# Sharing the low-half split of the normalised input between Vector and GpSimd, and rebalancing one-hot row building for the weight table between Vector and Scalar

A Trainium2 kernel in raw Bass, reviewed for correctness before it was run.

## The reference

~~~python
import math
import jax, jax.numpy as jnp
from jax import lax
import numpy as np
D_MODEL = 2048
BATCH = 1
SEQ = 256
DEPTH = 1
N_META = 16
GRID_W = 64
DA_HEADS = 8
DA_HEAD_DIM = 64
DA_V_DIM = 2 * DA_HEAD_DIM
DA_Q_BLOCK = 128
DA_QK_W = DA_HEADS * 2 * DA_HEAD_DIM
DA_V_W = DA_HEADS * DA_V_DIM
NA_HEADS = 16
NA_HEAD_DIM = 64
NA_W = NA_HEADS * NA_HEAD_DIM
NA_WIN_H = 8
NA_WIN_W = 16
IN_SPLITS = (DA_QK_W, DA_QK_W, DA_V_W, NA_W, NA_W, NA_W, D_MODEL, D_MODEL)
IN_COLS = sum(IN_SPLITS)
PEER_HEADS = 8
PEER_N_KEYS = 128
PEER_N_EXPERTS = PEER_N_KEYS * PEER_N_KEYS
PEER_KEY_DIM = 256
PEER_TOPK = 16
PEER_CHUNK = 128
EPS = 1e-6
kernel_name = "hybrid_diffattn_natten_peer_block"
def rms_norm(x, g):
    xf = x.astype(jnp.float32)
    y = xf * lax.rsqrt(jnp.mean(xf * xf, axis=-1, keepdims=True) + EPS)
    return (y * g.astype(jnp.float32)).astype(x.dtype)
def alibi_slopes(n_heads):
    return jnp.asarray(2.0 ** (-8.0 * np.arange(1, n_heads + 1) / n_heads), dtype=jnp.float32)
def diff_attention(q, k, v, lam, slopes):
    B, L, H = q.shape[0], q.shape[1], q.shape[2]
    scale = DA_HEAD_DIM ** -0.5
    kpos = jnp.arange(L, dtype=jnp.float32)
    def attend(q_blk, qpos):
        s = jnp.einsum('bqhcd,bkhcd->bchqk', q_blk, k).astype(jnp.float32) * scale
        bias = -slopes[:, None, None] * jnp.abs(qpos[:, None] - kpos[None, :])[None]
        p = jax.nn.softmax(s + bias, axis=-1)
        a = p[:, 0] - lam * p[:, 1]
        return jnp.einsum('bhqk,bkhe->bqhe', a.astype(v.dtype), v)
    meta_out = attend(q[:, :N_META], jnp.arange(N_META, dtype=jnp.float32))
    n_real = L - N_META
    nb = n_real // DA_Q_BLOCK
    q_real = q[:, N_META:].reshape(B, nb, DA_Q_BLOCK, H, 2, DA_HEAD_DIM).transpose(1, 0, 2, 3, 4, 5)
    qpos_real = (N_META + jnp.arange(n_real, dtype=jnp.float32)).reshape(nb, DA_Q_BLOCK)
    real_out = lax.map(lambda args: attend(args[0], args[1]), (q_real, qpos_real))
    real_out = real_out.transpose(1, 0, 2, 3, 4).reshape(B, n_real, H, DA_V_DIM)
    return jnp.concatenate([meta_out, real_out], axis=1)
def neighbourhood_attention(q, k, v, rpb):
    B, L, H, dh = q.shape
    n_real = L - N_META
    rows = n_real // GRID_W
    kh = min(NA_WIN_H, rows)
    kw = NA_WIN_W
    scale = dh ** -0.5
    qm, km, vm = q[:, :N_META], k[:, :N_META], v[:, :N_META]
    sm = jnp.einsum('bqhd,bmhd->bhqm', qm, km).astype(jnp.float32) * scale
    meta_out = jnp.einsum('bhqm,bmhd->bqhd', jax.nn.softmax(sm, axis=-1).astype(v.dtype), vm)
    qg = q[:, N_META:].reshape(B, rows, GRID_W, H, dh)
    kg = k[:, N_META:].reshape(B, rows, GRID_W, H, dh)
    vg = v[:, N_META:].reshape(B, rows, GRID_W, H, dh)
    cols = jnp.arange(GRID_W)
    col_start = jnp.clip(cols - kw // 2, 0, GRID_W - kw)
    col_idx = col_start[:, None] + jnp.arange(kw)[None, :]
    dc_idx = col_idx - cols[:, None] + (NA_WIN_W - 1)
    def attend_row(args):
        q_row, r = args
        r0 = jnp.clip(r - kh // 2, 0, rows - kh)
        k_rows = lax.dynamic_slice_in_dim(kg, r0, kh, axis=1)
        v_rows = lax.dynamic_slice_in_dim(vg, r0, kh, axis=1)
        k_nb = k_rows[:, :, col_idx]
        v_nb = v_rows[:, :, col_idx]
        s_win = jnp.einsum('bqhd,bjqwhd->bhqjw', q_row, k_nb).astype(jnp.float32) * scale
        dr_idx = r0 + jnp.arange(kh) - r + (NA_WIN_H - 1)
        bias = rpb[:, dr_idx[None, :, None], dc_idx[:, None, :]]
        s_win = s_win + bias.astype(jnp.float32)[None]
        s_meta = jnp.einsum('bqhd,bmhd->bhqm', q_row, km).astype(jnp.float32) * scale
        s = jnp.concatenate([s_win.reshape(B, H, GRID_W, kh * kw), s_meta], axis=-1)
        p = jax.nn.softmax(s, axis=-1).astype(v.dtype)
        p_win = p[..., :kh * kw].reshape(B, H, GRID_W, kh, kw)
        p_meta = p[..., kh * kw:]
        return (jnp.einsum('bhqjw,bjqwhd->bqhd', p_win, v_nb)
                + jnp.einsum('bhqm,bmhd->bqhd', p_meta, vm))
    out = lax.map(attend_row, (qg.transpose(1, 0, 2, 3, 4), jnp.arange(rows)))
    out = out.transpose(1, 0, 2, 3, 4).reshape(B, n_real, H, dh)
    return jnp.concatenate([meta_out, out], axis=1)
def peer_ffn(x, w_query, sub_keys, expert_u, expert_v):
    B, L, D = x.shape
    T = B * L
    n_chunks = -(-T // PEER_CHUNK)
    pad = n_chunks * PEER_CHUNK - T
    xt = jnp.pad(x.reshape(T, D), ((0, pad), (0, 0))).reshape(n_chunks, PEER_CHUNK, D)
    def chunk(xc):
        q = (xc @ w_query).reshape(PEER_CHUNK, PEER_HEADS, 2, PEER_KEY_DIM // 2)
        s = jnp.einsum('chpk,pnk->chpn', q, sub_keys).astype(jnp.float32)
        s1, i1 = lax.top_k(s[:, :, 0], PEER_TOPK)
        s2, i2 = lax.top_k(s[:, :, 1], PEER_TOPK)
        cand = (s1[..., :, None] + s2[..., None, :]).reshape(PEER_CHUNK, PEER_HEADS, PEER_TOPK * PEER_TOPK)
        sc, ci = lax.top_k(cand, PEER_TOPK)
        e = (jnp.take_along_axis(i1, ci // PEER_TOPK, axis=-1) * PEER_N_KEYS
             + jnp.take_along_axis(i2, ci % PEER_TOPK, axis=-1))
        g = jax.nn.softmax(sc, axis=-1)
        u = expert_u[e]
        v = expert_v[e]
        a = jax.nn.gelu(jnp.einsum('cd,chkd->chk', xc, u).astype(jnp.float32))
        return jnp.einsum('chk,chkd->cd', (g * a).astype(xc.dtype), v)
    out = lax.map(chunk, xt).reshape(n_chunks * PEER_CHUNK, D)[:T]
    return out.reshape(B, L, D)
def setup_inputs(seed: int = 0) -> dict:
    key = jax.random.key(seed)
    ks = jax.random.split(key, 24)
    f32 = jnp.float32
    nrm = lambda k, shape, s: jax.random.normal(k, shape, f32) * s
    gain = lambda k, shape: 1.0 + 0.01 * jax.random.normal(k, shape, f32)
    return {
        'x': nrm(ks[0], (BATCH, SEQ, D_MODEL), 1.0),
        'meta_tokens': nrm(ks[1], (N_META, D_MODEL), 1.0),
        'norm1_g': gain(ks[2], (DEPTH, D_MODEL)),
        'w_in': nrm(ks[3], (DEPTH, D_MODEL, IN_COLS), D_MODEL ** -0.5),
        'da_q_norm_g': gain(ks[4], (DEPTH, DA_HEAD_DIM)),
        'da_k_norm_g': gain(ks[5], (DEPTH, DA_HEAD_DIM)),
        'lambda_q1': nrm(ks[6], (DEPTH, DA_HEAD_DIM), 0.1),
        'lambda_k1': nrm(ks[7], (DEPTH, DA_HEAD_DIM), 0.1),
        'lambda_q2': nrm(ks[8], (DEPTH, DA_HEAD_DIM), 0.1),
        'lambda_k2': nrm(ks[9], (DEPTH, DA_HEAD_DIM), 0.1),
        'da_out_norm_g': gain(ks[10], (DEPTH, DA_V_DIM)),
        'na_q_norm_g': gain(ks[11], (DEPTH, NA_HEAD_DIM)),
        'na_k_norm_g': gain(ks[12], (DEPTH, NA_HEAD_DIM)),
        'na_rpb': nrm(ks[13], (DEPTH, NA_HEADS, 2 * NA_WIN_H - 1, 2 * NA_WIN_W - 1), 0.1),
        'w_branch_da': nrm(ks[14], (DEPTH, DA_V_W, D_MODEL), DA_V_W ** -0.5),
        'w_branch_na': nrm(ks[15], (DEPTH, NA_W, D_MODEL), NA_W ** -0.5),
        'w_out': nrm(ks[16], (DEPTH, D_MODEL, D_MODEL), D_MODEL ** -0.5),
        'norm2_g': gain(ks[17], (DEPTH, D_MODEL)),
        'peer_w_query': nrm(ks[18], (DEPTH, D_MODEL, PEER_HEADS * PEER_KEY_DIM), D_MODEL ** -0.5),
        'peer_sub_keys': nrm(ks[19], (DEPTH, 2, PEER_N_KEYS, PEER_KEY_DIM // 2), (PEER_KEY_DIM // 2) ** -0.5),
        'peer_u': nrm(ks[20], (DEPTH, PEER_N_EXPERTS, D_MODEL), D_MODEL ** -0.5),
        'peer_v': nrm(ks[21], (DEPTH, PEER_N_EXPERTS, D_MODEL), 0.5),
    }
def reference(x, meta_tokens, norm1_g, w_in, da_q_norm_g, da_k_norm_g, lambda_q1, lambda_k1,
              lambda_q2, lambda_k2, da_out_norm_g, na_q_norm_g, na_k_norm_g, na_rpb,
              w_branch_da, w_branch_na, w_out, norm2_g, peer_w_query, peer_sub_keys, peer_u, peer_v):
    B, S, D = x.shape
    L = S + N_META
    meta = jnp.broadcast_to(meta_tokens[None].astype(x.dtype), (B, N_META, D))
    h = jnp.concatenate([meta, x], axis=1)
    slopes = alibi_slopes(DA_HEADS)
    split_pts = [int(c) for c in np.cumsum(IN_SPLITS)[:-1]]
    for l in range(DEPTH):
        xn = rms_norm(h, norm1_g[l])
        proj = xn @ w_in[l]
        q_da, k_da, v_da, q_na, k_na, v_na, gate_da, gate_na = jnp.split(proj, split_pts, axis=-1)
        q_da = rms_norm(q_da.reshape(B, L, DA_HEADS, 2, DA_HEAD_DIM), da_q_norm_g[l])
        k_da = rms_norm(k_da.reshape(B, L, DA_HEADS, 2, DA_HEAD_DIM), da_k_norm_g[l])
        v_da = v_da.reshape(B, L, DA_HEADS, DA_V_DIM)
        lam_init = 0.8 - 0.6 * math.exp(-0.3 * l)
        lam = (jnp.exp(jnp.sum(lambda_q1[l].astype(jnp.float32) * lambda_k1[l].astype(jnp.float32)))
               - jnp.exp(jnp.sum(lambda_q2[l].astype(jnp.float32) * lambda_k2[l].astype(jnp.float32)))
               + lam_init)
        o_da = diff_attention(q_da, k_da, v_da, lam, slopes)
        o_da = rms_norm(o_da, da_out_norm_g[l]) * (1.0 - lam_init)
        y_da = o_da.reshape(B, L, DA_V_W) @ w_branch_da[l]
        q_na = rms_norm(q_na.reshape(B, L, NA_HEADS, NA_HEAD_DIM), na_q_norm_g[l])
        k_na = rms_norm(k_na.reshape(B, L, NA_HEADS, NA_HEAD_DIM), na_k_norm_g[l])
        v_na = v_na.reshape(B, L, NA_HEADS, NA_HEAD_DIM)
        o_na = neighbourhood_attention(q_na, k_na, v_na, na_rpb[l])
        y_na = o_na.reshape(B, L, NA_W) @ w_branch_na[l]
        mixed = jax.nn.sigmoid(gate_da) * y_da + jax.nn.sigmoid(gate_na) * y_na
        h = h + mixed @ w_out[l]
        h = h + peer_ffn(rms_norm(h, norm2_g[l]), peer_w_query[l], peer_sub_keys[l], peer_u[l], peer_v[l])
    return h[:, N_META:]
_drawn_inputs = setup_inputs
def setup_inputs(seed=0):
    import zlib
    import numpy as np
    out = dict(_drawn_inputs(seed))
    spreads = {}
    factors = {'da_q_norm_g': 3.941,
     'da_k_norm_g': 3.435,
     'lambda_k2': 4.151,
     'da_out_norm_g': 3.473,
     'na_q_norm_g': 8.0,
     'na_k_norm_g': 8.0}
    for name, (base, spread) in spreads.items():
        noise = np.random.default_rng([zlib.crc32(name.encode()), seed]).standard_normal(out[name].shape)
        drawn = base * np.exp(spread * noise) if base else spread * noise
        out[name] = __import__('jax').numpy.asarray(drawn.astype(out[name].dtype))
    for name, factor in factors.items():
        out[name] = (out[name] * factor).astype(out[name].dtype)
    return out
~~~

## The kernel before

This version passed the check below.

Parts that the change does not touch are left out, as marked.

~~~python
from contextlib import ExitStack
import numpy as np
import concourse.bass as bass
from concourse import mybir
F32 = mybir.dt.float32
F32R = mybir.dt.float32r
U32 = mybir.dt.uint32
ALU = mybir.AluOpType
ACT = mybir.ActivationFunctionType
AX = mybir.AxisListType
P = 128
D = 2048
KC = D // P
T = 256
META = 16
L = T + META
TT = T // P
HEADS = 8
DH = 64
GRID_W = 64
ROWS = T // GRID_W
RPB_H, RPB_W = 15, 31
RPB_PITCH = 128
WIN_W = 16
TOPK = 16
EPS = 1e-6
LAM_INIT = 0.2
MASKED = -1e30
LOWEST = -3.0e38
CH = 1024
RING = 4
RING_A = 5
BLOCKS_A = 10
CHUNKS_A = 2 * BLOCKS_A
BASE_B = HEADS * CHUNKS_A
BASE_C = BASE_B + 2 * KC
BASE_D = BASE_C + 2 * KC
EARLY = HEADS + 2
BASE_V = BASE_D + 2 * KC + 2 * EARLY
N_CHUNKS = BASE_D + 2 * KC + 4 * P
AHEAD = 3
G1, G2, GQD, GKD, GQN, GKN, GOD = 0, 16, 32, 33, 34, 35, 36
N_GAINS = 37
def block_kernel(nc, h_turned, gains, lambdas, alibi, na_mask, rpb, ident_d, ones_d, pair_ones_d, iota_d,
                 sub_keys, w_in, w_branch, w_out, w_query, peer_u, peer_v, out):
    ctx = ExitStack()
    with ctx:
        def sem(name):
            return ctx.enter_context(nc.semaphore(name))
# ... lines 50 to 66 left out
        cursor[0] = at_p + 10240
        iota = place("iota", [P, P], F32)
        ident = place("ident", [P, P], F32)
        ones = place("ones", [P, P], F32)
        pair_ones = place("pair_ones", [P, P], F32)
        gain = place("gain", [P, N_GAINS], F32)
        eps = place("eps", [P, 1], F32)
        one = place("one", [P, 1], F32)
        neg_lam = place("neg_lam", [P, 1], F32)
        lam_e = place("lam_e", [P, 2], F32)
# ... lines 77 to 109 left out
        sq_big = nc.alloc_sbuf_tensor_at("sq_big", [P, KC, L], F32, offset=at_w)
        xf = nc.alloc_sbuf_tensor_at("xf", [P, KC, L], F32, offset=at_w + 50176)
        cursor[0] = at_scratch
        m_hi = place("m_hi", [P, KC, T], F32R)
# ... lines 114 to 141 left out
        assert cursor[0] <= at_w + P * T * 4
        route_t = nc.alloc_sbuf_tensor_at("route_t", [P, 3, T], F32, offset=at_p)
        hot1 = nc.alloc_sbuf_tensor_at("hot1", [P, 2, 4, P], F32, offset=at_slot3)
        hot2 = nc.alloc_sbuf_tensor_at("hot2", [P, 2, 4, P], F32, offset=at_slot3 + 4096)
        hot_sq = nc.alloc_sbuf_tensor_at("hot_sq", [P, 2, P], F32, offset=at_p + 5120)
        p_hi = nc.alloc_sbuf_tensor_at("p_hi", [P, 2, T], F32R, offset=at_p)
        p_lo = nc.alloc_sbuf_tensor_at("p_lo", [P, 2, T], F32R, offset=at_p + 2048)
# ... lines 149 to 152 left out
        bank = [ctx.enter_context(nc.psum_tensor(f"bank{i}", [P, 512], F32)) for i in range(8)]
# ... lines 154 to 171 left out
        r_ready, normed = sem("r_ready"), sem("normed")
        xf_ready, x_hi_ready, x_lo_ready = sem("xf_ready"), sem("x_hi_ready"), sem("x_lo_ready")
        x_lo_pool = sem("x_lo_pool")
        vt_ready, v_turned, v_ready = sem("vt_ready"), sem("v_turned"), sem("v_ready")
        s_ready, max_ready, t_ready = sem("s_ready"), sem("max_ready"), sem("t_ready")
# ... lines 177 to 187 left out
        seeded, acc_ready = sem("seeded"), sem("acc_ready")
        hot1_ready, hot2_ready, hot2_last = sem("hot1_ready"), sem("hot2_ready"), sem("hot2_last")
        hot_sq_ready = sem("hot_sq_ready")
        table_done, table_ready, table_scaled = sem("table_done"), sem("table_ready"), sem("table_scaled")
        up_low, up_summed = sem("up_low"), sem("up_summed")
# ... lines 193 to 209 left out
        def split_hi(act, quad, slot):
            act.wait_ge(landed[slot], 16 * (quad + 1 - BASE_B // RING + BASE_B // RING_A))
            act.activation(chunk_hi[slot][:], chunk_raw[slot][:], ACT.Copy).then_inc(hi_ready, 1)
        def split_lo_at(dve, number, slot):
            dve.wait_ge(hi_ready, number + 1)
            dve.tensor_tensor(chunk_lo[slot][:], chunk_raw[slot][:], chunk_hi[slot][:].bitcast(F32),
                              ALU.subtract).then_inc(lo_ready, 1)
        def split_lo(dve, quad, slot):
            split_lo_at(dve, 4 * quad + slot, slot)
        def step(split, eng, quad, j):
            split(eng, quad + (j + AHEAD) // RING, (j + AHEAD) % RING)
        def products(pe, number, slot, outp, rhs_hi, rhs_lo, kc0, n, start, stop):
            pe.wait_ge(lo_ready, number + 1)
            for k in range(8):
                w_hi = chunk_hi[slot][:, k * P:(k + 1) * P]
                w_lo = chunk_lo[slot][:, k * P:(k + 1) * P]
                r_hi, r_lo = rhs_hi[:, kc0 + k, 0:n], rhs_lo[:, kc0 + k, 0:n]
                pe.matmul(outp, w_hi, r_lo, start=start and k == 0, stop=False)
                pe.matmul(outp, w_lo, r_hi, start=False, stop=False)
                last = pe.matmul(outp, w_hi, r_hi, start=False, stop=stop and k == 7)
            last.then_inc(chunk_used, 1)
        def choices(r, h):
            return route[:, r, :, bass.ds(h * TOPK, TOPK)]
        def low_rows(eng, g, src, n, before, done):
            eng.wait_ge(x_hi_ready, before + g + 1)
            eng.tensor_tensor(x_lo[:, 4 * g:4 * g + 4, 0:n], src[:, 4 * g:4 * g + 4, :],
                              x_hi[:, 4 * g:4 * g + 4, 0:n].bitcast(F32), ALU.subtract).then_inc(done, 1)
        QV = BASE_V // 4
        Q0 = QV - EARLY // 2
        NORMS = 5
        NORM_BLOCK = {0: 0, 1: 1, 2: 3, 3: 4}
        NORM_COLS = (T, L, T, L, T)
        block = ctx.enter_context(nc.Block())
        @block.sync
        def _(sp):
            sp.dma_start(ones[:], ones_d).then_inc(ones_in, 16)
            for g in range(4):
                sp.dma_start(h_t[:, 4 * g:4 * g + 4, :], h_turned[:, 4 * g:4 * g + 4, :]).then_inc(h_in[g], 16)
            sp.dma_start(gain[:], gains).then_inc(gain_in, 16)
            for j in range(2):
                load_chunk_a(sp, 0, j, w_in[j], first=True)
            for dst, src in ((pair_ones, pair_ones_d), (ident, ident_d), (da_bias, alibi), (iota, iota_d), (mask, na_mask)):
                sp.dma_start(dst[:], src).then_inc(const_in, 16)
            sp.dma_start(lam_v[:], lambdas).then_inc(lam_in, 16)
            for j in range(2, CHUNKS_A):
                load_chunk_a(sp, 0, j, w_in[j], first=j < RING_A)
            with sp.Fori(1, HEADS) as h:
                for j in range(CHUNKS_A):
                    load_chunk_a(sp, h, j, w_in[CHUNKS_A * h + j])
            for base, src in ((BASE_B, w_branch), (BASE_C, w_out)):
# ... lines 260 to 298 left out
        def _(pool):
            def load_rpb(h, par):
                for hh in range(2):
                    for tt in range(TT):
                        for half in range(2):
                            r = 2 * tt + half
                            src = skewed(rpb[h, hh, 7 - r, 0, GRID_W - 1:GRID_W])
                            pool.dma_start(rpb_t[half * GRID_W:(half + 1) * GRID_W, par, 2 * tt + hh, :]
                                           .rearrange("p (a b) -> p a b", a=ROWS), src).then_inc(rpb_in[par], 16)
            def skewed(first):
                return bass.AP(tensor=first.tensor, offset=first.offset,
                               ap=[[RPB_PITCH - 1, GRID_W], [GRID_W * RPB_PITCH, ROWS], [1, GRID_W]])
            def bias(h, par, rounds):
                pool.wait_ge(rpb_in[par], 128 * rounds)
                for u in range(4):
                    pool.tensor_tensor(na_bias[:, u, 0:T], rpb_t[:, par, u, :], mask[:], ALU.add) \
                        .then_inc(na_bias_ready, 1)
            pool.wait_ge(landed[1], 16)
            load_rpb(0, 0)
            load_rpb(1, 1)
            pool.wait_ge(lam_dots, 2)
            pool.wait_ge(const_in, 5 * 16)
            pool.memset(na_bias[:, :, T:L], 0.0).then_inc(na_bias_ready, 1)
            bias(0, 0, 1)
            pool.wait_ge(max_ready, 4)
            pool.tensor_scalar(da_bias[:], da_bias[:], 0.5, None, ALU.mult).then_inc(da_bias_ready, 1)
            def rest(h, par, rounds, more):
                pool.wait_ge(max_ready, 8 * h)
                bias(h, par, rounds)
                if not more:
                    return
                load_rpb(h + 1, 1 - par)
                wait_alone(pool, max_ready, 8 * h + 4)
                pool.tensor_scalar(da_bias[:], da_bias[:], 0.5, None, ALU.mult).then_inc(da_bias_ready, 1)
            with pool.Fori(0, 3) as i:
                rest(2 * i + 1, 1, i + 1, True)
                rest(2 * i + 2, 0, i + 2, True)
            rest(HEADS - 1, 1, 4, False)
            low_rows(pool, 0, x2f, T, 4, x_lo_pool)
            low_rows(pool, 2, x2f, T, 4, x_lo_pool)
            pool.wait_ge(lo_ready, BASE_D + AHEAD)
            with pool.Fori(0, HEADS // 2) as i:
                for j in range(12):
                    step(split_lo, pool, BASE_D // 4 + 3 * i, j)
            for j in range(4):
                step(split_lo, pool, QV - 1, j)
        @block.scalar
        def _(act):
            act.preload_act_table_set("natural_log_exp_and_others")
            for g in range(4):
                act.wait_ge(h_in[g], 16)
                act.activation(sq_big[:, 4 * g:4 * g + 4, :], h_t[:, 4 * g:4 * g + 4, :], ACT.Square) \
                    .then_inc(sq_ready, 1)
            split_hi_a(act, 0, 0)
            act.wait_ge(consts_set, 2)
            act.wait_ge(ms_ready, 1)
            act.activation(ln_r[:], ms[:, 0:L], ACT.Ln, scale=1.0 / D, bias=eps[:]).then_inc(ln_ready, 1)
            act.wait_ge(ln_ready, 1)
            act.activation(rstd[:], ln_r[:], ACT.Exp, scale=-0.5).then_inc(r_ready, 1)
            for g in range(4):
                act.wait_ge(xf_ready, g + 1)
                act.activation(x_hi[:, 4 * g:4 * g + 4, :], xf[:, 4 * g:4 * g + 4, :], ACT.Copy).then_inc(x_hi_ready, 1)
                if g == 1:
                    split_hi_a(act, 0, 1)
            split_hi_a(act, 0, 2)
            act.wait_ge(lam_dots, 2)
            act.activation(lam_e[:], lam_e[:], ACT.Exp).then_inc(lam_exp, 1)
            def head(h, first):
                def square(i):
                    n = NORM_COLS[i]
                    src = att if i == 4 else blk[NORM_BLOCK[i] % 2]
                    if i == 4:
                        act.wait_ge(pv_done, 3 * h + 1)
                    else:
                        act.wait_ge(chunk_used, CHUNKS_A * h + 2 * NORM_BLOCK[i] + 2)
                    act.activation(sq[:, 0:n], src[:, 0:n], ACT.Square).then_inc(sq_ready, 1)
                def rsqrt(i, width):
                    n = NORM_COLS[i]
                    act.wait_ge(ms_ready, NORMS * h + i + 2)
                    act.activation(ln_r[:, 0:n], ms[:, 0:n], ACT.Ln, scale=1.0 / width, bias=eps[:]) \
                        .then_inc(ln_ready, 1)
                    act.wait_ge(ln_ready, NORMS * h + i + 2)
                    if not (first and i == 0):
                        act.wait_ge(normed, NORMS * h + i)
                    act.activation(rstd[:, 0:n], ln_r[:, 0:n], ACT.Exp, scale=-0.5).then_inc(r_ready, 1)
                def copy_v(i):
                    act.wait_ge(chunk_used, CHUNKS_A * h + (6 if i == 0 else 12))
# ... lines 386 to 388 left out
                def exp_units(u0):
                    act.wait_ge(t_ready, 4 * h + u0 // 2 + 1)
                    buf = t_da if u0 < 4 else t_na
                    for u in (u0, u0 + 1):
                        act.activation(buf[:, u % 4, :], buf[:, u % 4, :], ACT.Exp, bias=stat_neg[:, u:u + 1],
                                       accum_out=stat_sum[:, u:u + 1]).then_inc(p_ready, 1)
                def gate(k):
                    act.wait_ge(chunk_used, CHUNKS_A * h + 14 + 2 * k)
                    if not (first and k == 0):
                        act.wait_ge(gate_ready, 4 * h + k)
                    act.activation(gate_e[:], blk[k % 2][:, 0:T], ACT.Exp, scale=-1.0).then_inc(gate_exp, 1)
                def copy_turned(i):
                    act.wait_ge(p_turned, 3 * h + i + 1)
# ... lines 402 to 434 left out
            def out_rows(i, first):
                for j in range(4):
                    if j % 2 == 1:
                        act.wait_ge(h2_ready, 2 * i + j // 2 + 1)
                        if not first:
                            act.wait_ge(sq2_used, 2 * i + j // 2 - 1)
                        act.activation(sq2[:, j // 2, :], h_t[:, 2 * i + j // 2, 0:T], ACT.Square).then_inc(sq2_ready, 1)
                    step(split_hi, act, BASE_C // 4 + i, j)
            out_rows(0, True)
            with act.Fori(1, HEADS) as i:
                out_rows(i, False)
            act.wait_ge(sq2_used, KC)
            act.activation(ln_r2[:], ms[:, 0:T], ACT.Ln, scale=1.0 / D, bias=eps[:]).then_inc(ln_ready, 1)
            act.wait_ge(ln_ready, NORMS * HEADS + 2)
            act.activation(rstd2[:], ln_r2[:], ACT.Exp, scale=-0.5).then_inc(r_ready, 1)
            for g in range(4):
                act.wait_ge(xf_ready, 4 + g + 1)
# ... lines 452 to 459 left out
            def route_head(i, r, first):
                h, base = 2 * i + r, BASE_D + 12 * i + 6 * r
                for j in range(6):
                    if j in (1, 3):
                        act.wait_ge(chunk_used, base + j + 1)
                        act.activation(q_sb[:, j // 2, :], blk[j // 2][:, 0:T], ACT.Copy).then_inc(q_ready, 1)
                    elif j == 4:
                        if not first:
                            act.wait_ge(routed, 2 * h - 2)
                        for p in range(2):
                            act.wait_ge(ps_ready, 2 * h + p + 1)
                            act.activation(s_sb[:, r, p::2, :], sc[p][:, 0:T].rearrange("p (a b) -> p a b", a=TT), ACT.Copy) \
                                .then_inc(ssb_ready, 1)
                    elif j == 5:
                        gelu_early(h, base + 6)
                    step(split_hi, act, BASE_D // 4 + 3 * i, 6 * r + j)
            route_head(0, 0, True)
            route_head(0, 1, True)
            with act.Fori(1, HEADS // 2) as i:
                route_head(i, 0, False)
                route_head(i, 1, False)
            for j in range(4):
                if j % 2 == 1:
                    gelu_early(HEADS + j // 2, BASE_V - 4 + j + 1)
                step(split_hi, act, QV - 1, j)
            act.wait_ge(route_ready, HEADS)
            act.activation(route[:, 2, :, :], route[:, 2, :, :], ACT.Exp).then_inc(g_exp_ready, 1)
            act.preload_act_table_set("gelu_apprx_tanh_and_others")
            for r in range(2):
                act.wait_ge(route_turned, r + 1)
                act.activation(route_t[:, r, :], turned[r], ACT.Copy).then_inc(route_t_ready, 1)
            def hot2_last_rows(i, par, first=False):
                if not first:
                    act.wait_ge(hot2_last, i)
                for k in range(2):
                    act.activation(hot_sq[:, k, :], iota[:], ACT.Square, scale=-1.0,
                                   bias=route_t[:, 1, bass.ds(4 * i + 2 + k, 1)]).then_inc(hot_sq_ready, 1)
                act.wait_ge(hot_sq_ready, 2 * i + 2)
                act.activation(hot2[:, par, 2:4, :], hot_sq[:], ACT.Relu, scale=-1.0, bias=one[:]).then_inc(hot2_last, 1)
            def table_out(i, k):
                act.wait_ge(table_scaled, i + 1)
                act.activation(w2[:, EARLY:P, bass.ds(4 * i, 4)],
                               bank[6 + k][:].rearrange("p (t e) -> p e t", t=4)[:, EARLY:P, :],
                               ACT.Copy).then_inc(table_ready, 1)
            def turn_round(i, k):
                act.wait_ge(table_done, 4 * i - 4)
                hot2_last_rows(i, k)
                table_out(i - 1, 1 - k)
            act.wait_ge(route_t_ready, 3)
            hot2_last_rows(0, 0, True)
            hot2_last_rows(1, 1)
            table_out(0, 0)
            with act.Fori(1, T // 8) as i:
                turn_round(2 * i, 0)
                turn_round(2 * i + 1, 1)
            table_out(T // 4 - 1, 1)
            def p_high(b, par):
                act.activation(p_hi[:, par, :], w2[:, b, :], ACT.Copy).then_inc(p_hi_ready, 1)
            act.wait_ge(table_scaled, T // 4)
# ... lines 519 to 542 left out
                round_(2 * i + 1, 1)
            act.wait_ge(chunk_used, N_CHUNKS - 1)
            for k in (0, 1, 4, 5):
                act.activation(out_sb[:, k, :], held[k][:], ACT.Copy).then_inc(out_ready, 1)
            act.wait_ge(chunk_used, N_CHUNKS)
            act.activation(out_sb[:, 2, :], held[2][:], ACT.Copy).then_inc(out_ready, 1)
        @block.vector
        def _(dve):
            dve.memset(eps[:], EPS).then_inc(consts_set, 1)
            dve.memset(one[:], 1.0).then_inc(consts_set, 1)
            split_lo_at(dve, 0, 0)
            dve.wait_ge(gain_in, 16)
            dve.wait_ge(r_ready, 1)
            def norm_rows(g, dst, src, n, col, rs):
                for kc in range(4 * g, 4 * g + 4):
                    ins = dve.scalar_tensor_tensor(dst[:, kc, :], src[:, kc, 0:n], gain[:, col + kc:col + kc + 1], rs[:],
                                                   ALU.mult, ALU.mult)
                ins.then_inc(xf_ready, 1)
            norm_rows(0, xf, h_t, L, G1, rstd)
            norm_rows(1, xf, h_t, L, G1, rstd)
            low_rows(dve, 0, xf, L, 0, x_lo_ready)
            low_rows(dve, 1, xf, L, 0, x_lo_ready)
            norm_rows(2, xf, h_t, L, G1, rstd)
            split_lo_at(dve, 1, 1)
            norm_rows(3, xf, h_t, L, G1, rstd)
            low_rows(dve, 2, xf, L, 0, x_lo_ready)
            low_rows(dve, 3, xf, L, 0, x_lo_ready)
            split_lo_at(dve, 2, 2)
            dve.wait_ge(lam_in, 16)
            for k in range(2):
                dve.tensor_tensor_reduce(lam_w[:], lam_v[:, 2 * k, :], lam_v[:, 2 * k + 1, :], 1.0, 0.0,
                                         ALU.mult, ALU.add, lam_e[:, k:k + 1]).then_inc(lam_dots, 1)
                dve.wait_ge(lam_dots, k + 1)
            dve.wait_ge(lam_exp, 1)
            dve.scalar_tensor_tensor(neg_lam[:], lam_e[:, 1:2], -LAM_INIT, lam_e[:, 0:1], ALU.add, ALU.subtract) \
                .then_inc(lam_done, 1)
            dve.tensor_scalar(gain[:, GQD:GQD + 1], gain[:, GQD:GQD + 1], DH ** -0.5, None, ALU.mult).then_inc(lam_step, 1)
            dve.tensor_scalar(gain[:, GQN:GQN + 1], gain[:, GQN:GQN + 1], DH ** -0.5, None, ALU.mult).then_inc(lam_step, 1)
            dve.tensor_scalar(gain[:, GOD:GOD + 1], gain[:, GOD:GOD + 1], 1.0 - LAM_INIT, None, ALU.mult).then_inc(lam_step, 1)
            dve.wait_ge(lam_step, 3)
            dve.wait_ge(lam_done, 1)
            dve.wait_ge(const_in, 5 * 16)
            def head(h, first):
                def scale(i):
                    dve.wait_ge(r_ready, NORMS * h + i + 2)
                    col = (GQD, GKD, GQN, GKN)[i]
# ... lines 589 to 597 left out
                def maxima(u0):
                    buf = t_da if u0 < 4 else t_na
                    for u in (u0, u0 + 1):
                        wait_alone(dve, s_ready, 8 * h + u + 1)
                        bias = da_bias[:, u // 2, :] if u < 4 else na_bias[:, u % 4, :]
                        dve.tensor_tensor_reduce(buf[:, u % 4, :], sc[u % 2][:, 0:L], bias, 1.0, MASKED,
                                                 ALU.add, ALU.max, stat_max[:, u:u + 1]).then_inc(max_ready, 1)
                    dve.wait_ge(max_ready, 8 * h + u0 + 2)
# ... lines 606 to 612 left out
                def mix_da():
# ... lines 614 to 620 left out
                    for tt in range(TT):
                        dve.wait_ge(mix_half, 2 * h + tt + 1)
                        ins = dve.scalar_tensor_tensor(t_da[:, 2 * tt, :], t_da[:, 2 * tt, :],
                                                       stat_inv[:, 2 * tt:2 * tt + 1], t_da[:, 2 * tt + 1, :],
                                                       ALU.mult, ALU.add)
                        ins.then_inc(p_normed, 1)
                def norm_na():
                    dve.wait_ge(p_ready, 8 * h + 8)
# ... lines 629 to 633 left out
                def tick(j):
                    split_lo_at(dve, CHUNKS_A * h + j + AHEAD, (j + AHEAD) % RING_A)
                tick(0); tick(1); tick(2)
                if not first:
                    dve.wait_ge(p_turned, 3 * h)
                    dve.wait_ge(da_bias_ready, h)
                tick(3); scale(0)
                tick(4); tick(5); scale(1)
                tick(6); v_rows(0); maxima(0)
                tick(7); maxima(2)
                tick(8); mix_da(); tick(9); scale(2)
                tick(10); tick(11); scale(3)
                tick(12); v_rows(1)
                dve.wait_ge(na_bias_ready, 1 + 4 * (h + 1))
# ... lines 648 to 694 left out
            norm_rows(2, x2f, h_t, T, G2, rstd2)
            low_rows(dve, 1, x2f, T, 4, x_lo_ready)
            norm_rows(3, x2f, h_t, T, G2, rstd2)
            low_rows(dve, 3, x2f, T, 4, x_lo_ready)
            def route_head(h, r):
                wait_alone(dve, ssb_ready, 2 * h + 2)
# ... lines 701 to 742 left out
                dve.tensor_tensor(eq[:], pos_f[:].rearrange("p t l k -> p (t l) k").unsqueeze(3)
                                  .broadcast_to([P, 4, TOPK, TOPK]),
                                  iota[:, 0:TOPK].unsqueeze(1).unsqueeze(1).broadcast_to([P, 4, TOPK, TOPK]),
                                  ALU.is_equal).then_inc(decode_step, 1)
                dve.wait_ge(decode_step, 6 * h + 5)
# ... lines 748 to 759 left out
            dve.wait_ge(g_inv_ready, 1)
            dve.reciprocal(g_inv[:], g_sum[:]).then_inc(g_inv_ready, 1)
            dve.wait_ge(g_inv_ready, 2)
            dve.tensor_tensor(by_head, by_head, g_inv[:].unsqueeze(3).broadcast_to([P, TT, HEADS, TOPK]),
                              ALU.mult).then_inc(route_ready, 1)
            dve.wait_ge(route_turned, 3)
            dve.tensor_copy(route_t[:, 2, :], turned[2]).then_inc(route_t_ready, 1)
            dve.wait_ge(route_t_ready, 3)
            def weigh_early(i, k):
                dve.wait_ge(table_done, 4 * i + 4)
                cells = w2[:, 0:EARLY, bass.ds(4 * i, 4)]
                dve.tensor_tensor(cells, bank[6 + k][:].rearrange("p (t e) -> p e t", t=4)[:, 0:EARLY, :], cells,
                                  ALU.mult).then_inc(table_scaled, 1)
            def hot_rows(i, par, first=False, weigh=True):
                if not first:
                    dve.wait_ge(table_done, 4 * i - 4)
                for k in range(4):
                    t = 4 * i + k
                    dve.tensor_scalar(hot1[:, par, k, :], iota[:], route_t[:, 0, bass.ds(t, 1)],
                                      route_t[:, 2, bass.ds(t, 1)], ALU.is_equal, ALU.mult).then_inc(hot1_ready, 1)
                    if k < 2:
                        dve.tensor_scalar(hot2[:, par, k, :], iota[:], route_t[:, 1, bass.ds(t, 1)], None,
                                          ALU.is_equal).then_inc(hot2_ready, 1)
                    if k == 1 and weigh:
                        weigh_early(i - 1, 1 - par)
            hot_rows(0, 0, first=True, weigh=False)
            hot_rows(1, 1, first=True)
            with dve.Fori(1, T // 8) as i:
                hot_rows(2 * i, 0)
                hot_rows(2 * i + 1, 1)
            weigh_early(T // 4 - 1, 1)
            def p_low(b, par, src):
                dve.wait_ge(p_hi_ready, b + 1)
                dve.tensor_tensor(p_lo[:, par, :], src, p_hi[:, par, :].bitcast(F32), ALU.subtract).then_inc(p_lo_ready, 1)
            def add_spare(b, k, used=None):
                if k == 0:
                    dve.wait_ge(spare_done, b + 1)
                else:
                    dve.wait_ge(chunk_used, used)
                dve.tensor_tensor(acc[:, k, :], spare[:], acc[:, k, :], ALU.add).then_inc(spare_added, 1)
            dve.wait_ge(table_scaled, T // 4)
# ... lines 801 to 832 left out
                round_(2 * i + 1, 1)
            add_spare(P - 1, 0)
            add_spare(P - 1, 1, N_CHUNKS)
            dve.tensor_copy(out_sb[:, 3, :], held[3][:]).then_inc(out3_ready, 1)
        @block.tensor
        def _(pe):
            pe.wait_ge(ones_in, 16)
            for kc in range(KC):
                if kc % 4 == 0:
                    pe.wait_ge(sq_ready, kc // 4 + 1)
                ins = pe.matmul(ms[:, 0:L], ones[:], sq_big[:, kc, :], start=kc == 0, stop=kc == KC - 1)
            ins.then_inc(ms_ready, 1)
            pe.wait_ge(const_in, 5 * 16)
            def head(h, first):
                def chunk(c):
                    j, half = c // 2, c % 2
                    w = T if j in (0, 3) or j > 5 else L
                    if half == 0:
                        free_bank(j)
                    if first and c < 2:
                        pe.wait_ge(x_lo_ready, 2 * c + 2)
                    products(pe, CHUNKS_A * h + c, c % RING_A, blk[j % 2][:, 0:w], x_hi, x_lo, 8 * half, w,
                             half == 0, half == 1)
                def free_bank(j):
                    if j < 2:
                        if not first:
                            pe.wait_ge(gate_exp, 4 * h - 1 + j)
                    elif j in (2, 3, 5, 6):
                        pe.wait_ge(normed, NORMS * h + {2: 1, 3: 2, 5: 3, 6: 4}[j])
                    elif j in (4, 7):
                        pe.wait_ge(vt_ready, 2 * h + (1 if j == 4 else 2))
                    else:
                        pe.wait_ge(gate_exp, 4 * h + j - 7)
                def mean_square(i):
                    w = NORM_COLS[i]
                    pe.wait_ge(sq_ready, NORMS * h + 4 + i + 1)
                    pe.matmul(ms[:, 0:w], (ones if i == 4 else pair_ones)[:], sq[:, 0:w], start=True, stop=True) \
                        .then_inc(ms_ready, 1)
                def turn_v(i):
                    pe.wait_ge(vt_ready, 2 * h + i + 1)
                    if i == 1:
                        pe.wait_ge(pt_ready, 6 * h + 2)
                    elif not first:
                        pe.wait_ge(pt_ready, 6 * h)
                    pe.transpose(turn[:, 0:P], v_t[:, 0:P], ident[:])
# ... lines 878 to 891 left out
                def turn_p(i):
                    if i == 0:
                        pe.wait_ge(v_ready, 4 * h + 2)
                        pe.wait_ge(p_normed, 6 * h + 2)
                    elif i == 1:
                        pe.wait_ge(v_ready, 4 * h + 4)
                        pe.wait_ge(p_normed, 6 * h + 4)
# ... lines 899 to 901 left out
                    for tt in range(TT):
                        src = t_da[:, 2 * tt, :] if i == 0 else t_na[:, 2 * tt + i - 1, :]
                        for kt in range(2):
                            pe.transpose(turn[:, kt * T + tt * P:kt * T + (tt + 1) * P], src[:, kt * P:(kt + 1) * P], ident[:])
                        ins = pe.transpose(turn_m[0:META, tt * P:(tt + 1) * P], src[:, T:L], ident[:])
                    ins.then_inc(p_turned, 1)
                def pv(i):
                    pe.wait_ge(pt_ready, 6 * h + 2 * i + 2)
                    if i == 0:
                        if not first:
                            pe.wait_ge(o_lo_ready, 2 * h)
                    elif i == 1:
                        pe.wait_ge(normed, NORMS * h + 5)
                    rows = slice(0, P) if i == 0 else slice((i - 1) * DH, i * DH)
# ... lines 916 to 971 left out
            def seed(k, n_bank):
                tt, dc = k // 4, k % 4
                for n in range(4):
                    ins = pe.matmul(bank[n_bank][:, n * P:(n + 1) * P], h_t[:, 4 * dc + n, tt * P:(tt + 1) * P], ident[:],
                                    start=n == 0, stop=True, skip_group_check=True)
                ins.then_inc(seeded, 1)
            pe.wait_ge(h2_ready, KC)
            for k in (5, 6, 7):
                seed(k, k)
            pe.wait_ge(ln_ready, NORMS * HEADS + 2)
            seed(2, 2)
            pe.wait_ge(subk_in, 16)
            def up_rows(b, quad, slot, first=False, between=None):
                if not first:
                    pe.wait_ge(gelu_ready, b)
                for s in range(2):
                    products(pe, 4 * quad + slot + s, slot + s, up[:, 0:T], x_hi, x_lo, 8 * s, T, s == 0, s == 1)
                    if s == 0 and between:
                        between()
            def query_head(i, r, first):
                h = 2 * i + r
                for p in range(2):
                    if not first and p == 0:
                        pe.wait_ge(q_ready, 2 * h)
                    for s in range(2):
                        n = 6 * r + 2 * p + s
                        if first and p == 0:
                            pe.wait_ge(x_lo_ready, 4 + s + 1)
                            pe.wait_ge(x_lo_pool, s + 1)
                        products(pe, BASE_D + 12 * i + n, n % 4, blk[p][:, 0:T], x_hi, x_lo, 8 * s, T, s == 0, s == 1)
                def scores():
                    if not first:
                        pe.wait_ge(ssb_ready, 2 * h)
                    for p in range(2):
                        pe.wait_ge(q_ready, 2 * h + p + 1)
                        for tt in range(TT):
                            ins = pe.matmul(sc[p][:, tt * P:(tt + 1) * P], q_sb[:, p, tt * P:(tt + 1) * P], subk[:, p, :],
                                            start=True, stop=True)
                        ins.then_inc(ps_ready, 1)
                if first:
                    pe.wait_ge(acc_ready, 1)
                n = 6 * r + 4
                up_rows(h, BASE_D // 4 + 3 * i + n // 4, n % 4, first, scores)
            query_head(0, 0, True)
            query_head(0, 1, False)
            with pe.Fori(1, HEADS // 2) as i:
                query_head(i, 0, False)
                query_head(i, 1, False)
            for n in range(2):
                up_rows(HEADS + n, QV - 1, 2 * n)
            pe.wait_ge(q_ready, 2 * HEADS)
            pe.wait_ge(ssb_ready, 2 * HEADS)
            for k in (0, 1, 3, 4):
                seed(k, k)
            pe.wait_ge(routed, 2 * HEADS)
            pe.wait_ge(acc_ready, 2)
            pe.wait_ge(gelu_ready, EARLY)
            for r in range(3):
                if r == 2:
                    pe.wait_ge(route_ready, HEADS + 1)
                    pe.wait_ge(route_t_ready, 1)
                for tt in range(TT):
                    ins = pe.transpose(turned[r][:, tt * P:(tt + 1) * P], route[:, r, tt, :], ident[:])
                ins.then_inc(route_turned, 1)
            def table(i, k, first):
                if not first:
                    pe.wait_ge(table_ready, i - 1)
                for n in range(4):
                    pe.wait_ge(hot1_ready, 4 * i + n + 1)
                    if n < 2:
                        pe.wait_ge(hot2_ready, 2 * i + n + 1)
                    elif n == 2:
                        pe.wait_ge(hot2_last, i + 1)
                    pe.matmul(bank[6 + k][:, n * P:(n + 1) * P], hot2[:, k, n, :], hot1[:, k, n, :], start=True, stop=True) \
                        .then_inc(table_done, 1)
            table(0, 0, True)
            table(1, 1, True)
            with pe.Fori(1, T // 8) as i:
                table(2 * i, 0, False)
                table(2 * i + 1, 1, False)
            def up_rows_paired(b, quad, slot):
                pe.wait_ge(gelu_ready, b)
                for s in range(2):
                    pe.wait_ge(lo_ready, 4 * quad + slot + s + 1)
                    for k in range(8):
                        cols = slice(k * P, (k + 1) * P)
                        first, last = s == 0 and k == 0, s == 1 and k == 7
                        pe.matmul(up[:], chunk_hi[slot + s][:, cols], x_parts[:, 8 * s + k, :, 0:T],
                                  start=first, stop=last, skip_group_check=True)
                        ins = pe.matmul(up[:, T:2 * T], chunk_lo[slot + s][:, cols], x_hi[:, 8 * s + k, 0:T],
                                        start=False, stop=last, skip_group_check=True)
                    ins.then_inc(chunk_used, 1)
            def down_tile(outp, tt, par, slot, dcl, start, stop):
                a_hi = p_hi[:, par, tt * P:(tt + 1) * P]
                a_lo = p_lo[:, par, tt * P:(tt + 1) * P]
                cols = slice(dcl * 512, (dcl + 1) * 512)
                pe.matmul(outp, a_hi, chunk_lo[slot][:, cols], start=start, stop=False, skip_group_check=True)
                pe.matmul(outp, a_lo, chunk_hi[slot][:, cols], start=False, stop=False, skip_group_check=True)
                return pe.matmul(outp, a_hi, chunk_hi[slot][:, cols], start=False, stop=stop, skip_group_check=True)
            def down_rows(b, par, quad, slot, first):
                pe.wait_ge(p_lo_ready, b + 1)
                pe.wait_ge(lo_ready, 4 * quad + slot + 1)
                for k in (0, 1, 4, 5):
                    ins = down_tile(held[k][:], k // 4, par, slot, k % 4, False, True)
                ins.then_inc(chunk_used, 1)
                slot += 1
                pe.wait_ge(lo_ready, 4 * quad + slot + 1)
                for n, k in enumerate((6, 2, 3, 7)):
                    if k >= 6:
                        if not (first and k == 6):
                            pe.wait_ge(spare_added, 2 * b + k - 6)
                        ins = down_tile(spare[:], 1, par, slot, k - 6, True, True)
                        if k == 6:
                            ins.then_inc(spare_done, 1)
                    else:
                        ins = down_tile(held[k][:], 0, par, slot, k - 2, False, True)
                ins.then_inc(chunk_used, 1)
            pe.wait_ge(table_ready, T // 4)
            down_rows(0, 0, QV, 0, True)
# ... lines 1091 to 1100 left out
def kernel(**inputs):
# ... lines 1102 to 1147 left out
    for name in ("h_turned", "gains", "lambdas", "alibi", "na_mask", "rpb", "ident_d", "ones_d", "pair_ones_d",
# ... lines 1149 to 1151 left out
        args.append(nc.dram_tensor(f"in_{name}", a.shape, mybir.dt.from_np(a.dtype), kind="ExternalInput").ap())
    out = nc.dram_tensor("out_h", (T, D), F32, kind="ExternalOutput").ap()
# ... lines 1154 to 1157 left out
~~~

## The change

The change shortens two stretches where one engine holds up the rest. At the start, GpSimd takes row groups 0 and 2 of the residual `x_lo` while Vector keeps groups 1 and 3, and the second weight chunk is split earlier so that TensorE can begin sooner. In the expert-table stage, `DVE_ROWS = (2, 3)` has Vector build two `hot2` rows on even steps and three on odd ones, so that Scalar builds two and one, with a single `hot_sq_ready` increment per step. The waits in `chunk`, `query_head` and `table` are renumbered to match.

~~~diff
--- before.py
+++ after.py
@@ -235,8 +235,9 @@
             eng.tensor_tensor(x_lo[:, 4 * g:4 * g + 4, 0:n], src[:, 4 * g:4 * g + 4, :],
                               x_hi[:, 4 * g:4 * g + 4, 0:n].bitcast(F32), ALU.subtract).then_inc(done, 1)
         QV = BASE_V // 4
         Q0 = QV - EARLY // 2
+        DVE_ROWS = (2, 3)
         NORMS = 5
         NORM_BLOCK = {0: 0, 1: 1, 2: 3, 3: 4}
         NORM_COLS = (T, L, T, L, T)
         block = ctx.enter_context(nc.Block())
@@ -315,8 +316,10 @@
                         .then_inc(na_bias_ready, 1)
             pool.wait_ge(landed[1], 16)
             load_rpb(0, 0)
             load_rpb(1, 1)
+            low_rows(pool, 0, xf, L, 0, x_lo_pool)
+            low_rows(pool, 2, xf, L, 0, x_lo_pool)
             pool.wait_ge(lam_dots, 2)
             pool.wait_ge(const_in, 5 * 16)
             pool.memset(na_bias[:, :, T:L], 0.0).then_inc(na_bias_ready, 1)
             bias(0, 0, 1)
@@ -357,9 +360,9 @@
             act.activation(rstd[:], ln_r[:], ACT.Exp, scale=-0.5).then_inc(r_ready, 1)
             for g in range(4):
                 act.wait_ge(xf_ready, g + 1)
                 act.activation(x_hi[:, 4 * g:4 * g + 4, :], xf[:, 4 * g:4 * g + 4, :], ACT.Copy).then_inc(x_hi_ready, 1)
-                if g == 1:
+                if g == 0:
                     split_hi_a(act, 0, 1)
             split_hi_a(act, 0, 2)
             act.wait_ge(lam_dots, 2)
             act.activation(lam_e[:], lam_e[:], ACT.Exp).then_inc(lam_exp, 1)
@@ -490,13 +493,16 @@
                 act.activation(route_t[:, r, :], turned[r], ACT.Copy).then_inc(route_t_ready, 1)
             def hot2_last_rows(i, par, first=False):
                 if not first:
                     act.wait_ge(hot2_last, i)
-                for k in range(2):
-                    act.activation(hot_sq[:, k, :], iota[:], ACT.Square, scale=-1.0,
-                                   bias=route_t[:, 1, bass.ds(4 * i + 2 + k, 1)]).then_inc(hot_sq_ready, 1)
-                act.wait_ge(hot_sq_ready, 2 * i + 2)
-                act.activation(hot2[:, par, 2:4, :], hot_sq[:], ACT.Relu, scale=-1.0, bias=one[:]).then_inc(hot2_last, 1)
+                n = 4 - DVE_ROWS[par]
+                for k in range(n):
+                    ins = act.activation(hot_sq[:, k, :], iota[:], ACT.Square, scale=-1.0,
+                                         bias=route_t[:, 1, bass.ds(4 * i + 4 - n + k, 1)])
+                ins.then_inc(hot_sq_ready, 1)
+                act.wait_ge(hot_sq_ready, i + 1)
+                act.activation(hot2[:, par, 4 - n:4, :], hot_sq[:, 0:n, :], ACT.Relu, scale=-1.0,
+                               bias=one[:]).then_inc(hot2_last, 1)
             def table_out(i, k):
                 act.wait_ge(table_scaled, i + 1)
                 act.activation(w2[:, EARLY:P, bass.ds(4 * i, 4)],
                                bank[6 + k][:].rearrange("p (t e) -> p e t", t=4)[:, EARLY:P, :],
@@ -559,14 +565,12 @@
                                                    ALU.mult, ALU.mult)
                 ins.then_inc(xf_ready, 1)
             norm_rows(0, xf, h_t, L, G1, rstd)
             norm_rows(1, xf, h_t, L, G1, rstd)
-            low_rows(dve, 0, xf, L, 0, x_lo_ready)
+            split_lo_at(dve, 1, 1)
             low_rows(dve, 1, xf, L, 0, x_lo_ready)
             norm_rows(2, xf, h_t, L, G1, rstd)
-            split_lo_at(dve, 1, 1)
             norm_rows(3, xf, h_t, L, G1, rstd)
-            low_rows(dve, 2, xf, L, 0, x_lo_ready)
             low_rows(dve, 3, xf, L, 0, x_lo_ready)
             split_lo_at(dve, 2, 2)
             dve.wait_ge(lam_in, 16)
             for k in range(2):
@@ -776,9 +780,9 @@
                 for k in range(4):
                     t = 4 * i + k
                     dve.tensor_scalar(hot1[:, par, k, :], iota[:], route_t[:, 0, bass.ds(t, 1)],
                                       route_t[:, 2, bass.ds(t, 1)], ALU.is_equal, ALU.mult).then_inc(hot1_ready, 1)
-                    if k < 2:
+                    if k < DVE_ROWS[par]:
                         dve.tensor_scalar(hot2[:, par, k, :], iota[:], route_t[:, 1, bass.ds(t, 1)], None,
                                           ALU.is_equal).then_inc(hot2_ready, 1)
                     if k == 1 and weigh:
                         weigh_early(i - 1, 1 - par)
@@ -849,9 +853,10 @@
                     w = T if j in (0, 3) or j > 5 else L
                     if half == 0:
                         free_bank(j)
                     if first and c < 2:
-                        pe.wait_ge(x_lo_ready, 2 * c + 2)
+                        pe.wait_ge(x_lo_ready, c + 1)
+                        pe.wait_ge(x_lo_pool, c + 1)
                     products(pe, CHUNKS_A * h + c, c % RING_A, blk[j % 2][:, 0:w], x_hi, x_lo, 8 * half, w,
                              half == 0, half == 1)
                 def free_bank(j):
                     if j < 2:
@@ -995,10 +1000,10 @@
                         pe.wait_ge(q_ready, 2 * h)
                     for s in range(2):
                         n = 6 * r + 2 * p + s
                         if first and p == 0:
-                            pe.wait_ge(x_lo_ready, 4 + s + 1)
-                            pe.wait_ge(x_lo_pool, s + 1)
+                            pe.wait_ge(x_lo_ready, 2 + s + 1)
+                            pe.wait_ge(x_lo_pool, 2 + s + 1)
                         products(pe, BASE_D + 12 * i + n, n % 4, blk[p][:, 0:T], x_hi, x_lo, 8 * s, T, s == 0, s == 1)
                 def scores():
                     if not first:
                         pe.wait_ge(ssb_ready, 2 * h)
@@ -1032,24 +1037,25 @@
                     pe.wait_ge(route_t_ready, 1)
                 for tt in range(TT):
                     ins = pe.transpose(turned[r][:, tt * P:(tt + 1) * P], route[:, r, tt, :], ident[:])
                 ins.then_inc(route_turned, 1)
-            def table(i, k, first):
+            def table(m, k, first):
+                i = 2 * m + k
                 if not first:
                     pe.wait_ge(table_ready, i - 1)
                 for n in range(4):
                     pe.wait_ge(hot1_ready, 4 * i + n + 1)
-                    if n < 2:
-                        pe.wait_ge(hot2_ready, 2 * i + n + 1)
-                    elif n == 2:
+                    if n < DVE_ROWS[k]:
+                        pe.wait_ge(hot2_ready, sum(DVE_ROWS) * m + DVE_ROWS[0] * k + n + 1)
+                    elif n == DVE_ROWS[k]:
                         pe.wait_ge(hot2_last, i + 1)
                     pe.matmul(bank[6 + k][:, n * P:(n + 1) * P], hot2[:, k, n, :], hot1[:, k, n, :], start=True, stop=True) \
                         .then_inc(table_done, 1)
             table(0, 0, True)
-            table(1, 1, True)
+            table(0, 1, True)
             with pe.Fori(1, T // 8) as i:
-                table(2 * i, 0, False)
-                table(2 * i + 1, 1, False)
+                table(i, 0, False)
+                table(i, 1, False)
             def up_rows_paired(b, quad, slot):
                 pe.wait_ge(gelu_ready, b)
                 for s in range(2):
                     pe.wait_ge(lo_ready, 4 * quad + slot + s + 1)
~~~

## The check

The check is the build for the chip, then a run in the instruction-level simulator with its race detector on. The run must end, and the outputs must be finite and agree with the reference within bounds. The ways it can end:

A. it passes
B. a data race: two accesses to the same memory (SBUF, PSUM or DRAM) that nothing orders, a PSUM bank conflict among them
C. a semaphore race: a wait that different increments can meet, or an increment or clear that is not ordered with a wait and can change what the wait sees
D. deadlock or hang: instructions wait on each other for ever, whether the build finds the cycle, the simulator stops, or the run times out
E. NaN or inf turns up in an output or on the way
F. wrong values: finite, but they differ from the reference by more than the check allows
G. a read of memory that was never written or still holds another tile's data, or an access out of bounds
H. the build refuses the kernel: no space, an operand or instruction that the hardware rules do not allow, or a check of the builder such as low-precision accumulation
I. the chip stops the program with an error

## The review, before the run

**First-norm split, counts.** `x_lo_ready` now gets 2 increments in the first norm (groups 1, 3) and 2 in the second. `x_lo_pool` likewise gets 2 and 2 (groups 0, 2).
- Chunk c=0 reads kc 0..7, which is groups 0 and 1. It waits for `x_lo_ready` 1 and `x_lo_pool` 1, so both are written.
- Chunk c=1 waits for 2 and 2, which covers groups 3 and 2.
- `query_head` waits for 3/3 and then 4/4, which match the second-norm groups in the same order.
- Each semaphore has one incrementing engine, so no other increment can satisfy these waits.

**First-norm split, data order.** GpSimd reads `xf` after `eng.wait_ge(x_hi_ready, before + g + 1)`. Scalar raised that after `act.wait_ge(xf_ready, g + 1)`, so Vector's write precedes the read transitively. `x_lo` rows of the two engines are disjoint. TensorE's reads of `x_hi` are covered because Vector's groups 1 and 3 wait for `x_hi_ready` 2 and 4.

**Progress.** Scalar splits chunk 1 after group 0, needing only `landed[1]`. Vector's `split_lo_at(dve, 1, 1)` comes after `norm_rows` 0 and 1, so `hi_ready` 2 is reachable. `lo_ready` still rises in order 0, 1, 2. GpSimd blocks on `x_hi_ready` 3, which needs `norm_rows(2)`; nothing before that on Vector or Scalar waits for GpSimd. The RPB loads are issued beforehand.

**Reuse of `xf`.** This deserves the least trust, because the layout is partly omitted. GpSimd is a new reader, and `lam_dots` no longer implies that every `x_lo` subtraction is finished. A tenant written after `chunk_used` reaches 2 is safe, since TensorE's chunk 1 waits for `x_lo_pool` 2.

The offset 50176 equals 17408 + 32768, which is one [16, 272] fp32 array plus two [16, 256] arrays. That suggests `xf` lies over long-lived head outputs or gates, which are written late. The early constant DMAs were never ordered behind `xf`, so they cannot overlap it.

**hot2 counts.** Vector adds 2 for even i and 3 for odd i.
- Before step 2m the total is 5m, and before 2m+1 it is 5m+2.
- The wait `sum(DVE_ROWS) * m + DVE_ROWS[0] * k + n + 1` gives 5m+1..5m+2 for k=0 and 5m+3..5m+5 for k=1.
- The last trip, m=31, ends at 160, the exact total.
- Row 2 (k=0) or row 3 (k=1) waits `hot2_last` i+1, one increment per step.

**hot_sq.** Only the last Square increments, as `norm_rows` already does with its last instruction. The wait i+1 matches one increment per call. `act.wait_ge(hot2_last, i)` protects `hot_sq` from the previous Relu. The bias column `4 * i + 4 - n + k` is 4i+2, 4i+3 for n=2 and 4i+3 for n=1. Destination and source both have n rows.

**hot2 reuse.** Both engines wait `table_done` 4i-4, which finishes step i-2 of the same parity. The extra Vector row stays inside the same 4096 bytes. On its first use Vector is already past `route_turned` 3 and `route_t_ready` 3.

**Table deadlock.** Vector's third row on odd i comes after `weigh_early(i - 1, ...)`, which needs only table i-1, whose rows were issued in the previous step. Table 1 needs `hot2_ready` 5, produced after weighing table 0. The cycle stays open.

**PSUM.** Banks 6 and 7 keep `table_ready` i-1, `table_done` 4i+4 and `table_scaled` i+1 unchanged.

**Numerics and legality.** `is_equal` and relu(1−d²) are both exact for integer indices. GpSimd already ran the same F32R subtraction in the second norm, so only the column count is new. Multiplying a loop value by 5 already occurs as `NORMS * h`.

An omitted wait on the old `x_lo_ready` totals would hang. None is visible, and both consumers shown were renumbered.

A 88%, B 5%, C 1%, D 3%, E 0.5%, F 1%, G 0.5%, H 0.5%, I 0.5%.
Forecast: A

## The result

The version passed the check.

## Which parts matter

Each of these was run through the same check:

- the change without its part at lines 494 to 568 (from `for k in range(2):`) of the kernel before: failed with a data race ("RaceCondition: Single-core race (core 0) / WRITE(x_parts_49) without proper synchronization with prior op WRITE(x_parts_49) which is DVE instruction #12, but this WRITE is only synchronized with DVE instructions through #7. / Prior Instruction I-1896 : DVE TensorTensor wait:S[x_hi_ready]>=1 out=[dt.float32r@x_parts_49_set+272:[[8704, 128], [544, 4], [1, 272]]] in=[dt.float32@xf_103_set:[[4352, 128], [1, 1088]], dt.float32@x_parts_49_set:[[8704, 128], [544, 4], [1, 272]]] op=AluOpType.subtract  update:S[x_lo_ready]++1")
- the change without its part at lines 780 to 853 (from `if k < 2:`) of the kernel before: failed with a data race ("RaceCondition: Single-core race (core 0) / READ(x_parts_49) without proper synchronization with prior op WRITE(x_parts_49) which is Pool instruction #22, but this READ is only synchronized with Pool instructions through #4. / Prior Instruction I-757 :  PL TensorTensor wait:S[x_hi_ready]>=1 out=[dt.float32r@x_parts_49_set+272:[[8704, 128], [544, 4], [1, 272]]] in=[dt.float32@xf_103_set:[[4352, 128], [1, 1088]], dt.float32@x_parts_49_set:[[8704, 128], [544, 4], [1, 272]]] op=AluOpType.subtract  update:S[x_lo_pool]++1")

## Why

The version passes, and the two partial runs bear only on the first-norm split of `x_lo`. They show that, with the new GpSimd calls in place, both the removal of the matching Vector calls and the new TensorE waits are needed; a run without the GpSimd calls was not made.

**One writer per group.** GpSimd gains `low_rows(pool, 0, xf, L, 0, x_lo_pool)` and the same call for group 2. Vector drops groups 0 and 2 and keeps 1 and 3.

The run without lines 494 to 568 leaves the old Vector calls in place. Groups 0 and 2 then have two writers with nothing between them. The tool reports a write to `x_parts_49` against a prior Vector subtract that waits for `x_hi_ready` 1, which is group 0. The second write is synchronised with Vector only through instruction 7, while the prior write is instruction 12. Equal values do not excuse this; the detector looks at order.

**TensorE waits for both writers.** Chunk 0 reads kc 0 to 7, which is groups 0 and 1, and now waits `pe.wait_ge(x_lo_ready, c + 1)` and `pe.wait_ge(x_lo_pool, c + 1)`.

The run without lines 780 to 853 keeps the old wait of `2 * c + 2` on Vector's semaphore alone. TensorE then reads `x_parts_49` unordered against the GpSimd subtract of group 0. Vector's two increments now stand for groups 1 and 3, so the old number no longer means "groups 0 and 1". With the old wait, chunk 1 would also have asked for 4 when Vector raises only 2 in the first norm. That run stopped at the race, so the hang itself was not run.

**Second norm.** Each semaphore starts it at 2, so `query_head` waits for 3 and then 4 on both. The old value 5 on `x_lo_ready` exceeds the total of 4. The old values 1 and 2 on `x_lo_pool` would already be met by the first norm and would order nothing. Neither slip was run.

**Source data.** `eng.wait_ge(x_hi_ready, before + g + 1)` follows Scalar's copy, which itself waited for `xf_ready`. GpSimd's reads of `xf` therefore come after Vector's writes. Later tenants of those bytes are partly out of view. The pass shows that the detector found no unordered access there in the simulated run.

**One-hot rows.** Vector adds 2 to `hot2_ready` on even steps and 3 on odd ones. `table` waits for 5m+1 and 5m+2 when k=0, and for 5m+3 to 5m+5 when k=1. At m=31 the last wait is 160, which is the full count.

Scalar fills rows `4 - n` to 3. Its Relu takes `hot_sq[:, 0:n, :]` as input, and `hot_sq_ready` rises once per call, matched by `act.wait_ge(hot_sq_ready, i + 1)`. Reuse of a `hot2` half still waits for `table_done` 4i-4 on both engines.

Vector's third row on an odd step comes after `weigh_early(i - 1, 1 - par)`. That needs only table i-1, whose Vector rows are issued in the previous step and whose Scalar rows wait only for earlier steps, so no cycle closes.

**What is not settled.** Both partial runs also undo a piece of the one-hot change, but each stops at the earlier `x_parts_49` race. The row split, the `hot_sq_ready` count and the `query_head` renumbering rest on the full pass and the counting above. Moving `split_lo_at(dve, 1, 1)` and `split_hi_a(act, 0, 1)` earlier was not run separately either.

## On a chip

The pass does not show that the rebalancing saves time on a chip. The Trainium skill page on SBUF says that a Vector instruction with two SBUF inputs and a GpSimd instruction that reads SBUF exclude each other on a shared port, so the split subtractions may block one another. Whether GpSimd's subtraction rounds exactly as Vector's does on the chip rests on nothing shown.

## The review in hindsight

The forecast was right. The deciding step was counting each semaphore by its own engine: "`x_lo_ready` now gets 2 increments in the first norm (groups 1, 3) and 2 in the second", followed by matching chunk 0 to groups 0 and 1 and the second norm to 3/3 and 4/4. Both partial runs failed in exactly that area, once with a second writer and once with a reader waiting for only one of the two writers.

The `hot2_ready` arithmetic to 160 and the check of the third row against `weigh_early` also hold in the code.

One weak step is the reuse of `xf`, where the offset 50176 is decomposed into guessed tenants and "suggests" late writes. The review marked this place as least trusted, and the full pass closed it, not that argument.

## What to carry to other kernels

When part of a producer's work moves to another engine, check that the old producer gives it up, because two engines writing the same bytes with nothing to order them is a race even if the values agree. Then check that every consumer that reads rows from both engines is ordered after both, as here by waits on both semaphores. An old threshold on the old semaphore can still be reached while standing for different data, so restate which rows each count now means.
